# A change to a kernel

A Trainium2 kernel in Tile for eight cores. Each change is traced through the code before it is run; then its result is given, and at the end why.

## The inputs

From the reference program:

~~~python
D_MODEL = 1024
BATCH = 1
SEQ = 256
DEPTH = 2
N_A_LAYERS = DEPTH // 2
N_B_LAYERS = DEPTH - N_A_LAYERS
EPS = 1e-6
N_ADA = 6
MLSTM_HEADS = 4
MLSTM_QK_DIM = D_MODEL // (2 * MLSTM_HEADS)
MLSTM_V_DIM = D_MODEL // MLSTM_HEADS
MLSTM_CHUNK = 64
GATE_SOFTCAP = 15.0
MLSTM_QK_W = MLSTM_HEADS * MLSTM_QK_DIM
MLSTM_V_W = MLSTM_HEADS * MLSTM_V_DIM
MLSTM_PROJ = 2 * MLSTM_QK_W + MLSTM_V_W + D_MODEL + 2 * MLSTM_HEADS
FOX_HEADS = 8
FOX_HEAD_DIM = D_MODEL // FOX_HEADS
Q_BLOCK = 128
PEER_HEADS = 8
PEER_KEYS = 128
PEER_EXPERTS = PEER_KEYS * PEER_KEYS
PEER_QUERY_DIM = 256
PEER_HALF = PEER_QUERY_DIM // 2
PEER_TOPK = 16
PEER_TOKEN_CHUNK = 128
kernel_name = "yoco_mlstm_fox_peer_adaln"
F32 = jnp.float32
_drawn_inputs = setup_float32
def setup_float32(seed: int = 0) -> dict:
    key = jax.random.key(0)
    ks = jax.random.split(key, 26)
    D = D_MODEL
    s = D ** -0.5
    def nrm(k, shape, scale):
        return jax.random.normal(k, shape, F32) * scale
    def gain(k, shape):
        return 1.0 + 0.02 * jax.random.normal(k, shape, F32)
    return {
        "x": nrm(ks[0], (BATCH, SEQ, D), 1.0),
        "c": nrm(ks[1], (BATCH, D), 1.0),
        "ada_w": nrm(ks[2], (DEPTH, D, N_ADA * D), s),
        "ada_b": nrm(ks[3], (DEPTH, N_ADA * D), 0.02),
        "mix_norm": gain(ks[4], (DEPTH, D)),
        "ffn_norm": gain(ks[5], (DEPTH, D)),
        "a_w_in": nrm(ks[6], (N_A_LAYERS, D, MLSTM_PROJ), s),
        "a_b_i": nrm(ks[7], (N_A_LAYERS, MLSTM_HEADS), 0.1),
        "a_b_f": 3.0 + 3.0 * jax.random.uniform(ks[8], (N_A_LAYERS, MLSTM_HEADS), F32),
        "a_h_norm": gain(ks[9], (N_A_LAYERS, D)),
        "a_w_out": nrm(ks[10], (N_A_LAYERS, D, D), s),
        "kv_ada_w": nrm(ks[11], (D, 2 * D), s),
        "kv_ada_b": nrm(ks[12], (2 * D,), 0.02),
        "kv_norm": gain(ks[13], (D,)),
        "kv_w": nrm(ks[14], (D, 2 * D + FOX_HEADS), s),
        "kv_b_f": 2.0 + 0.5 * jax.random.normal(ks[15], (FOX_HEADS,), F32),
        "kv_k_norm": gain(ks[16], (FOX_HEAD_DIM,)),
        "b_w_qo": nrm(ks[17], (N_B_LAYERS, D, 2 * D), s),
        "b_q_norm": gain(ks[18], (N_B_LAYERS, FOX_HEAD_DIM)),
        "b_w_out": nrm(ks[19], (N_B_LAYERS, D, D), s),
        "peer_wq": nrm(ks[20], (DEPTH, D, PEER_HEADS * PEER_QUERY_DIM), s),
        "peer_subkeys": nrm(ks[21], (DEPTH, 2, PEER_KEYS, PEER_HALF), PEER_HALF ** -0.5),
        "peer_u": nrm(ks[22], (DEPTH, PEER_EXPERTS, D), s),
        "peer_v": nrm(ks[23], (DEPTH, PEER_EXPERTS, D), PEER_HEADS ** -0.5),
    }
def setup_float32(seed=0):
    import zlib
    import numpy as np
    out = dict(_drawn_inputs(seed))
    spreads = {}
    factors = {'a_b_i': 8.0,
     'a_h_norm': 3.208,
     'kv_ada_b': 4.393,
     'kv_norm': 6.573,
     'kv_k_norm': 7.718,
     'b_q_norm': 8.0}
    for name, (base, spread) in spreads.items():
        noise = np.random.default_rng([zlib.crc32(name.encode()), seed]).standard_normal(out[name].shape)
        drawn = base * np.exp(spread * noise) if base else spread * noise
        out[name] = __import__('jax').numpy.asarray(drawn.astype(out[name].dtype))
    for name, factor in factors.items():
        out[name] = (out[name] * factor).astype(out[name].dtype)
    return out
def setup_inputs():
    return {k: jnp.asarray(v).astype(jnp.bfloat16) for k, v in setup_float32(0).items()}
~~~

## The kernel

This version passes the check below. Parts that the changes do not touch are left out, as marked.

~~~python
import numpy as np
import concourse.bass as bass
import concourse.tile as tile
from concourse import mybir
F32 = mybir.dt.float32
BF = mybir.dt.bfloat16
U32 = mybir.dt.uint32
AF = mybir.ActivationFunctionType
OP = mybir.AluOpType
AX = mybir.AxisListType
EPS = 1e-6
T = 256
D = 1024
NEG = -1.0e30
ALL8 = ("core_a", "core_b", "hbm")
GROUPS = [list(range(8))]
def input_shard_spec():
    return {
        "peer_wq": (None, None, ALL8),
        "a_w_out": (None, None, ALL8),
        "b_w_out": (None, None, ALL8),
        "peer_u": (None, ALL8, None),
        "peer_v": (None, ALL8, None),
    }
def kernel(tc, ins, outs):
# ... lines 26 to 29 left out
    def ds(start, n):
        return bass.ds(start, n)
# ... lines 32 to 40 left out
    ):
        def bank(dtype=F32, n=512):
            return ps.tile([128, n], dtype, name="bank", tag="bank")
        def bankb(dtype=F32, n=512):
            return psb.tile([128, n], dtype, name="bankb", tag="bankb")
        def exchange(out_ap, in_ap, **kw):
            with tc.collective(replica_groups=GROUPS, shared_outs=[out_ap], sems=1) as cc:
                (recv,) = cc.sems
                inc = cc.remote_dma_broadcast_einops(out_ap, in_ap, remote_sem=recv, **kw)
                cc.wait_inc(recv, inc, acquire=[out_ap])
        SYNC = mybir.DependencyInfo(mybir.DependencyClass.Sync, mybir.DependencyReason.DATA)
        NOSYNC = mybir.DependencyInfo(mybir.DependencyClass.NoSync, mybir.DependencyReason.DATA)
        chain = [None]
        def load(out, in_, gate=None):
            i = sp.dma_start(out=out, in_=in_)
            if chain[0] is not None:
                tc.add_manual_dep(i.ins, chain[0].ins.name, NOSYNC, reason="order of the loads")
            if gate is not None:
                after(i, gate)
            chain[0] = i
            return i
        def after(later, earlier):
            tc.add_manual_dep(later.ins, earlier.ins.name, SYNC, reason="order of the transfers")
        act.preload_act_table_set("natural_log_exp_and_others")
        crow = cst.tile([8, 128], BF, name="crow")
        sp.dma_start(out=crow[:], in_=ins["c"].rearrange("a (k p) -> (a k) p", p=128))
        early = wts.tile([128, 16384], BF, name="early", tag="vw")
        stage_a = early[:, 14336:16384].rearrange("p (k n) -> p k n", k=8)
        adaw = ins["ada_w"]
        apid = act.partition_id()
        rows_a = cst.tile([2, 128], BF, name="rows_a")
        act.dma_start(out=rows_a[:], in_=ins["ada_b"][0, ds(apid * 256, 256)].rearrange("(k p) -> k p", p=128))
        sp.dma_start(out=stage_a, in_=adaw[0, :, ds(pid * 256, 256)].rearrange("(k p) n -> p k n", p=128))
        xin = early[:, 12288:14336].rearrange("p (b d) -> p b d", b=2)
        sp.dma_start(out=xin, in_=ins["x"][0].rearrange("(b p) d -> p b d", p=128))
        rows = cst.tile([56, 128], BF, name="rows")
        sp.dma_start(out=rows[0:16, :], in_=ins["mix_norm"].rearrange("l (k p) -> (l k) p", p=128))
        sp.dma_start(out=rows[16:32, :], in_=ins["ffn_norm"].rearrange("l (k p) -> (l k) p", p=128))
        sp.dma_start(out=rows[32:40, :], in_=ins["kv_norm"].rearrange("(k p) -> k p", p=128))
        sp.dma_start(out=rows[40:41, :], in_=ins["a_h_norm"][0, ds(pid * 128, 128)].rearrange("(k p) -> k p", p=128))
        sp.dma_start(out=rows[41:42, :], in_=ins["b_q_norm"][0].rearrange("(k p) -> k p", p=128))
        sp.dma_start(out=rows[42:43, :], in_=ins["kv_k_norm"].rearrange("(k p) -> k p", p=128))
        sp.dma_start(out=rows[43:44, :], in_=ins["kv_k_norm"].rearrange("(k p) -> k p", p=128))
        gb = cst.tile([1, 4], BF, name="gb")
        sp.dma_start(out=gb[:, 0:1], in_=ins["a_b_i"][0:1, ds(head, 1)])
# ... lines 86 to 90 left out
        ident = cst.tile([128, 128], BF, name="ident")
        identf = cst.tile([128, 128], F32, name="identf")
# ... lines 93 to 96 left out
        ones_b = cst.tile([128, 128], BF, name="ones_b")
        dve.memset(ones_b[:], 1.0)
        ones_ff = cst.tile([128, 128], F32, name="ones_ff")
        dve.memset(ones_ff[:], 1.0)
        ones_f = cst.tile([1, 256], F32, name="ones_f")
        dve.memset(ones_f[:], 1.0)
        epsc = cst.tile([128, 1], F32, name="epsc")
        dve.memset(epsc[:], EPS)
        maskT = cst.tile([128, 128], BF, name="maskT")
        maskQ = cst.tile([128, 128], BF, name="maskQ")
# ... lines 107 to 112 left out
        tri2 = cst.tile([128, 256], F32, name="tri2")
# ... lines 114 to 116 left out
        iota16 = cst.tile([128, 16], BF, name="iota16")
        pool.iota(iota16[:], pattern=[[1, 16]], base=0, channel_multiplier=0, allow_small_or_imprecise_dtypes=True)
        iota_j = cst.tile([128, 128, 16], BF, name="iota_j")
# ... lines 120 to 122 left out
        cf = cst.tile([128, 8], F32, name="cf")
        sg = cst.tile([128, 8], F32, name="sg")
        dve.tensor_copy(cf[:], pcc[:, 0:8])
        dve.tensor_scalar(sg[:], cf[:], -1.0, 80.0, op0=OP.mult, op1=OP.min)
        act.activation(sg[:], sg[:], AF.Exp)
        dve.tensor_scalar(sg[:], sg[:], 1.0, None, op0=OP.add)
        dve.reciprocal(sg[:], sg[:])
        dve.tensor_tensor(cf[:], cf[:], sg[:], op=OP.mult)
        def split3(dst, src, tmp_ap):
            for i in range(3):
                dve.tensor_copy(dst[:, :, i], src)
                if i < 2:
                    dve.tensor_tensor(src, src, dst[:, :, i], op=OP.subtract)
        csT = cst.tile([128, 8, 3], BF, name="csT")
        split3(csT, cf[:], sg)
        def matvec(blocks, nm):
            n = len(blocks)
            p = bank()
            for b, (sw, i) in enumerate(blocks):
                for k in range(8):
                    pe.matmul(p[:, b * 3:b * 3 + 3], lhsT=sw[:, k, i * 128:(i + 1) * 128], rhs=csT[:, k, :],
                              start=(k == 0), stop=(k == 7))
            o = cst.tile([128, n], F32, name=nm)
            dve.tensor_reduce(o[:], p[:, 0:3 * n].rearrange("p (b i) -> p b i", i=3), axis=AX.X, op=OP.add)
            return o
        bcol = bank()
        pe.matmul(bcol[:, 0:2], lhsT=rows_a[:], rhs=ident[0:2, 0:2], start=True, stop=True)
        bA = cst.tile([128, 2], F32, name="bA")
        act.copy(bA[:], bcol[:, 0:2])
        modA_s = matvec([(stage_a, 0), (stage_a, 1)], "modA_s")
        g_mod = dve.tensor_tensor(modA_s[:], modA_s[:], bA[:], op=OP.add)
        modA = cst.tile([128, 8, 2], F32, name="modA")
        exchange(modA[:], modA_s[:], repeat="R p f -> S p R f")
        NW = 642
        w_in = wts.tile([128, 8, NW], BF, name="w_in", tag="wmix")
        wsrc = ins["a_w_in"][0].rearrange("(k p) n -> p k n", p=128)
        for n0, src, n in ((640, head + 3072, 1), (641, head + 3076, 1), (0, head * 128, 128), (128, head * 128 + 512, 128),
                           (256, pid * 128 + 1024, 128), (384, head * 512 + 1152 - pid * 128, 128), (512, pid * 128 + 2048, 128)):
            load(w_in[:, :, n0:n0 + n], wsrc[:, :, ds(src, n)], g_mod)
        stage_b = early[:, 0:4096].rearrange("p (k n) -> p k n", k=8)
        load(out=stage_b, in_=adaw[0, :, ds(pid * 512 + 2048, 512)].rearrange("(k p) n -> p k n", p=128))
        stage_c = early[:, 4096:8192].rearrange("p (k n) -> p k n", k=8)
        load(out=stage_c, in_=adaw[1, :, ds(pid * 768, 512)].rearrange("(k p) n -> p k n", p=128))
        stage_d = early[:, 8192:12288].rearrange("p (k n) -> p k n", k=8)
        load(out=stage_d[:, :, 0:256], in_=adaw[1, :, ds(pid * 768 + 512, 256)].rearrange("(k p) n -> p k n", p=128))
        load(out=stage_d[:, :, 256:512], in_=ins["kv_ada_w"][:, ds(pid * 256, 256)].rearrange("(k p) n -> p k n", p=128))
        wout = []
        for l, nm in enumerate(("a_w_out", "b_w_out")):
            w = cst.tile([128, 8, 128], BF, name="w_out%d" % l)
            wout.append(w)
        def load_wout(l, nm):
            load(out=wout[l][:], in_=ins[nm][0].rearrange("(k p) n -> p k n", p=128))
        skr = [cst.tile([128, 2, 128], BF, name="skr%d" % l) for l in range(2)]
        def load_wq(l):
            load(out=skr[l][:], in_=ins["peer_subkeys"][l].rearrange("h k d -> k h d"))
            w = wts.tile([128, 8, 256], BF, name="wq", tag="wq")
            load(out=w[:], in_=ins["peer_wq"][l].rearrange("(k p) n -> p k n", p=128))
            return w
        def load_v(l, gate):
            w = wts.tile([128, 16, D], BF, name="vw", tag="vw")
            for q in range(4):
                load(w[:, q * 4:q * 4 + 4, :],
                     ins["peer_v"][l, q * 512:(q + 1) * 512, :].rearrange("(k p) n -> p k n", p=128), gate)
            return w
        def load_u(l):
            res = []
            for q in range(8):
                w = stg.tile([128, 2, D], BF, name="us", tag="stage")
                load(out=w[:], in_=ins["peer_u"][l, q * 256:(q + 1) * 256, :].rearrange("(k p) n -> p k n", p=128))
                res.append(w)
            return res
        wq0 = load_wq(0)
        load_wout(0, "a_w_out")
        us0 = load_u(0)
        xT0 = st.tile([128, 8, T], BF, name="xT0", tag="xs")
        xtp = []
        for tb in range(2):
            pt = bankb(BF, 1024)
            for k in range(8):
                pe.transpose(pt[:, k * 128:(k + 1) * 128], xin[:, tb, k * 128:(k + 1) * 128], ident[:])
            xtp.append(pt)
        ssx = tmp.tile([128, 2], F32, name="ssx", tag="ssx", bufs=1)
        for tb in range(2):
            sqx = st.tile([128, D], F32, name="sqx%d" % tb, tag=("hb", "za")[tb])
# ... lines 207 to 209 left out
            else:
                act.activation(sqx[:], xin[:, tb, :], AF.Square, accum_out=ssx[:, tb:tb + 1])
        def rstd_small(dst, src, n):
            act.activation(dst, src, AF.Ln, scale=1.0 / n, bias=epsc[:])
            act.activation(dst, dst, AF.Exp, scale=-0.5)
        rstd_small(ssx[:], ssx[:], D)
        r0p = bank()
        for tb in range(2):
            dg = tmp.tile([128, 128], F32, name="dg", tag="dg")
            dve.tensor_scalar(dg[:], identf[:], ssx[:, tb:tb + 1], None, op0=OP.mult)
            pe.matmul(r0p[:, tb * 128:(tb + 1) * 128], lhsT=ones_ff[:], rhs=dg[:], start=True, stop=True)
        r0 = tmp.tile([128, T], F32, name="r0", tag="rstd")
        dve.tensor_copy(r0[:], r0p[:, 0:T])
        for tb in range(2):
            (act.copy if tb else dve.tensor_copy)(xT0[:, :, tb * 128:(tb + 1) * 128],
                                                  xtp[tb][:].rearrange("p (k t) -> p k t", k=8))
        def rstd_from(ps_ap, n):
            r = tmp.tile([128, T], F32, name="rstd", tag="rstd")
            rstd_small(r[:], ps_ap, n)
            return r
        xh0 = st.tile([128, 8, T], F32, name="xh0", tag="hb")
# ... lines 231 to 234 left out
        cols = cst.tile([128, 56], F32, name="cols")
        act.copy(cols[:], pcol[:, 0:56])
        gbf = cst.tile([1, 4], F32, name="gbf")
        dve.tensor_copy(gbf[:, 0:3], gb[:, 0:3])
        gbc = cst.tile([128, 4], F32, name="gbc")
# ... lines 240 to 242 left out
        def gaincol(name, gain, sc):
            a = cst.tile([128, 8], F32, name=name)
            dve.scalar_tensor_tensor(a[:], in0=sc, scalar=1.0, in1=gain, op0=OP.add, op1=OP.mult)
            return a
        modA_f = modA[:].rearrange("p r f -> p (r f)")
        A_m0, sh_m0 = gaincol("A_m0", cols[:, 0:8], modA_f[:, 8:16]), modA_f[:, 0:8]
        xnhl = st.tile([128, 2, 8, T], BF, name="xnhl", tag="xn2")
        for k in range(8):
            x32 = tmp.tile([128, T], F32, name="x32", tag="x32")
# ... lines 252 to 255 left out
        def shift_out(wf, sh3, nm, m=128):
            p = bank()
            for k in range(8):
                pe.matmul(p[0:m, 0:3], lhsT=wf(k), rhs=sh3[:, k, :], start=(k == 0), stop=(k == 7))
            o = cst.tile([128, 1], F32, name=nm)
            dve.tensor_reduce(o[0:m, :], p[0:m, 0:3], axis=AX.X, op=OP.add)
            return o
        def proj3(dst, w, c0, l0, x):
            n = 0
            for a, b, c in ((w[0], 0, c0), (w[0], 1, c0), (w[1], 0, l0)):
                for k in range(8):
                    pe.matmul(dst, lhsT=a[:, k, c:c + 128], rhs=x[:, k, b, :], start=(n == 0), stop=(n == 23))
                    n += 1
        def publish(xo, window=None):
            hl = tmp.tile([128, 2, T], BF, name="hl", tag="hl", bufs=1)
            act.copy(hl[:, 0, :], xo[:])
            sqo = tmp.tile([128, T], F32, name="sqo", tag="sqk")
            act.activation(sqo[:], xo[:], AF.Square)
            dve.tensor_tensor(hl[:, 1, :], xo[:], hl[:, 0, :], op=OP.subtract)
            xall = st.tile([128, 8, 2, T], BF, name="xall", tag="xall")
            prow_ = bank()
            pe.matmul(prow_[0:1, 0:T], lhsT=ones_ff[:, 0:1], rhs=sqo[:], start=True, stop=True)
            ssr = tmp.tile([1, T], F32, name="ssr", tag="ssr", bufs=1)
            act.copy(ssr[:], prow_[0:1, 0:T])
            ssall = tmp.tile([8, T], F32, name="ssall", tag="ssall", bufs=1)
# ... lines 281 to 292 left out
            rcol = tmp.tile([128, 2], F32, name="rcol", tag="rcol")
            rstd_small(rcol[:], pr[:, T:T + 2], D)
            return xall, rstd_from(pr[:, 0:T], D), rcol
        def softplus_neg(src_ps, nm):
            t = tmp.tile([128, T], F32, name=nm, tag="sgt", bufs=1)
            dve.tensor_scalar(t[:], src_ps, -1.0, 40.0, op0=OP.mult, op1=OP.min)
            act.activation(t[:], t[:], AF.Exp)
            act.activation(t[:], t[:], AF.Ln, bias=1.0)
            return t
        def mix_out(zhl, nterm, w, gi, xo, window=None):
            zall = st.tile([128, 8, nterm, T], BF, name="zall", tag="za")
            exchange(zall[:], zhl[:, 0:nterm, :], repeat="R p h f -> S p R h f")
            if window is not None:
                window()
            py = bank()
            n = 0
            for k in range(8):
                for b in range(nterm):
                    pe.matmul(py[:, 0:T], lhsT=w[:, k, :], rhs=zall[:, k, b, :], start=(n == 0), stop=(n == 8 * nterm - 1))
                    n += 1
            xo2 = tmp.tile([128, T], F32, name="xo2", tag="xown")
            dve.scalar_tensor_tensor(xo2[:], in0=py[:, 0:T], scalar=gown[:, gi:gi + 1], in1=xo[:], op0=OP.mult, op1=OP.add)
            return xo2
        class PrepU:
            def __init__(self, us):
                self.us, self.n, self.uT = us, 0, None
            def to(self, n, eng=(0, 1)):
                if self.uT is None:
                    self.uT = wts.tile([128, 8, 2048], BF, name="uT", tag="uT")
                while self.n < n:
                    i = self.n
                    pt = bankb(BF, 1024)
                    for k in range(8):
                        pe.transpose(pt[:, k * 128:(k + 1) * 128], self.us[i // 2][:, i % 2, k * 128:(k + 1) * 128], ident[:])
                    (dve.tensor_copy, act.copy)[eng[i % len(eng)]](
                        self.uT[:, :, i * 128:(i + 1) * 128], pt[:].rearrange("p (k e) -> p k e", k=8))
                    self.n += 1
        def prep_wk(l, wq_t, A, sh3):
            skT = cst.tile([128, 2, 128], BF, name="skT%d" % l)
            skTf = tmp.tile([128, 2, 128], F32, name="skTf", tag="skTf", bufs=1)
            pt = bankb(BF, 1024)
            for p in range(2):
                pe.transpose(pt[:, p * 128:(p + 1) * 128], skr[l][:, p, :], ident[:])
            dve.tensor_copy(skT[:], pt[:, 0:256].rearrange("p (a k) -> p a k", a=2))
            dve.tensor_copy(skTf[:], skT[:])
            wqT = tmp.tile([128, 2, D], BF, name="wqT", tag="oi", bufs=1)
            for p in range(2):
                pt = bankb(BF, 1024)
                for k in range(8):
                    pe.transpose(pt[:, k * 128:(k + 1) * 128], wq_t[:, k, p * 128:(p + 1) * 128], ident[:])
                (dve.tensor_copy if p else act.copy)(wqT[:, p, :], pt[:])
            hi = wts.tile([128, 8, 256], BF, name="wk_hi%d" % l, tag="wk_hi")
            lo = wts.tile([128, 8, 256], BF, name="wk_lo%d" % l, tag="wk_lo") if l == 0 else None
            for k in range(8):
                pb = bank()
                for p in range(2):
                    pe.matmul(pb[:, p * 128:(p + 1) * 128], lhsT=wqT[:, p, k * 128:(k + 1) * 128], rhs=skT[:, p, :],
                              start=True, stop=True)
                act.activation(hi[:, k, :], pb[:, 0:256], AF.Identity, scale=A[:, k:k + 1])
                if lo is not None:
                    dve.scalar_tensor_tensor(lo[:, k, :], in0=pb[:, 0:256], scalar=A[:, k:k + 1], in1=hi[:, k, :],
                                             op0=OP.mult, op1=OP.subtract)
            cbc = cst.tile([128, 256], F32, name="cbc%d" % l)
            pc = bank()
            for p in range(2):
                c = shift_out(lambda k: wq_t[:, k, p * 128:(p + 1) * 128], sh3, "cq%d%d" % (l, p))
                cb = tmp.tile([128, 128], F32, name="cb", tag="dg")
                dve.tensor_copy(cb[:], c[:].to_broadcast([128, 128]))
                pe.matmul(pc[:, p * 128:(p + 1) * 128], lhsT=cb[:], rhs=skTf[:, p, :], start=True, stop=True)
            dve.tensor_copy(cbc[:], pc[:, 0:256])
            return hi, lo, cbc
        def zipped(*gens):
            gens = list(gens)
            while gens:
                gens = [g for g in gens if next(g, "end") != "end"]
        def peer(l, xo, wk, U, vw, A, sh, gi, window=None, loads=None, fill=None, fill_y=None):
            xall, r, rcol = publish(xo, window)
            hi, lo, cbc = wk() if callable(wk) else wk
            s = tmp.tile([128, 2, 256], F32, name="s", tag="s", bufs=1)
            terms = ((hi, 0), (hi, 1), (lo, 0)) if l == 0 else ((hi, 0),)
            for tb in range(2):
                psc = bank()
# ... lines 375 to 379 left out
                        n += 1
                i = dve.scalar_tensor_tensor(s[:, tb, :], in0=psc[:, 0:256], scalar=rcol[:, tb:tb + 1], in1=cbc[:],
                                             op0=OP.mult, op1=OP.add)
                if tb == 0 and loads is not None:
                    vw = loads(i)
            xn = st.tile([128, 8, T], BF, name="xn", tag="xs")
            for k in range(8):
                xk_ = tmp.tile([128, T], F32, name="xk_", tag="sqk")
                pool.tensor_tensor(xk_[:], xall[:, k, 0, :], r[:], op=OP.mult)
                act.activation(xn[:, k, :], xk_[:], AF.Identity, scale=A[:, k:k + 1], bias=sh[:, k:k + 1])
            ab = st.tile([128, 16, T], BF, name="ab", tag="hb")
            def dense(i2):
                U.to(i2 * 2 + 2, (1,))
                pa = bankb()
                for ii in range(2):
                    i = i2 * 2 + ii
                    for k in range(8):
                        pe.matmul(pa[:, ii * T:(ii + 1) * T], lhsT=U.uT[:, k, i * 128:(i + 1) * 128], rhs=xn[:, k, :],
                                  start=(k == 0), stop=(k == 7))
                act.activation(ab[:, i2 * 2:i2 * 2 + 2, :], pa[:].rearrange("p (a t) -> p a t", a=2), AF.Gelu)
            top = tmp.tile([128, 2, 2, 16], F32, name="top", tag="top", bufs=1)
            topi = tmp.tile([128, 2, 2, 16], U32, name="topi", tag="topi", bufs=1)
            best = tmp.tile([128, 2, 16], F32, name="best", tag="best", bufs=1)
            posi = tmp.tile([128, 2, 16], U32, name="posi", tag="posi", bufs=1)
            pk = tmp.tile([128, 3, 2, 16], F32, name="pk", tag="pk", bufs=1)
            pos_u = tmp.tile([128, 2, 2, 16], U32, name="pos_u", tag="pos_u", bufs=1)
            pos_b = tmp.tile([128, 2, 2, 16], BF, name="pos_b", tag="pos_b", bufs=1)
            top_b = tmp.tile([128, 2, 2, 16], BF, name="top_b", tag="top_b", bufs=1)
            def top16(vals, out, outi, w):
                dve.max(out[:, 0:8], vals)
                yield
                rest = tmp.tile([128, w], F32, name="rest", tag="rest" if w == 256 else "resth", bufs=1 if w == 256 else 3)
                dve.match_replace(rest[:], out[:, 0:8], vals, -3.0e38)
                yield
                dve.max_index(outi[:, 0:8], out[:, 0:8], vals)
                yield
                dve.max(out[:, 8:16], rest[:])
                yield
                dve.max_index(outi[:, 8:16], out[:, 8:16], rest[:])
                yield
            def half(tb, p):
                return top16(s[:, tb, p * 128:(p + 1) * 128], top[:, tb, p, :], topi[:, tb, p, :], 128)
            def pairs(tb):
                cand = tmp.tile([128, 16, 16], F32, name="cand", tag="cand", bufs=1)
                dve.tensor_tensor(cand[:], top[:, tb, 0, :].unsqueeze(2).to_broadcast([128, 16, 16]),
                                  top[:, tb, 1, :].unsqueeze(1).to_broadcast([128, 16, 16]), op=OP.add)
                yield
                yield from top16(cand[:].rearrange("p a b -> p (a b)"), best[:, tb, :], posi[:, tb, :], 256)
            def lookup(tb):
# ... lines 429 to 437 left out
                for a in range(2):
                    oh = tmp.tile([128, 16, 16], BF, name="oh", tag="oh")
# ... lines 440 to 450 left out
            gt = tmp.tile([128, 2, 16], F32, name="gt", tag="gt", bufs=1)
            zs = tmp.tile([128, 2], F32, name="zs", tag="zs", bufs=1)
# ... lines 453 to 472 left out
            pks = tmp.tile([16, 3, T], BF, name="pks", tag="pks", bufs=1)
# ... lines 474 to 476 left out
            sel = tmp.tile([128, 3, 32], BF, name="sel", tag="sel", bufs=1)
# ... lines 478 to 480 left out
            hb = st.tile([128, 2, 16, 128], BF, name="hb", tag="xn2")
            xo2 = tmp.tile([128, T], F32, name="xo2", tag="xown")
            gs2 = st.tile([128, 2, 8, 16, 16], BF, name="gs2", tag="za")
            gr2 = st.tile([128, 2, 8, 16, 16], BF, name="gr2", tag="xall")
            ypart2 = st.tile([128, 2, 8, 128], BF, name="ypart2", tag="xs")
            def onehot(nm, a, t0):
                o = tmp.tile([128, 128, 16], BF, name=nm, tag=nm, bufs=2 if nm == "oj" else 1)
                dve.tensor_tensor(o[:], sel[:, a, t0:t0 + 16].unsqueeze(1).to_broadcast([128, 128, 16]), iota_j[:],
                                  op=OP.is_equal)
                return o
            def gated(o, t0):
                dve.tensor_tensor(o[:], o[:], sel[:, 2, t0:t0 + 16].unsqueeze(1).to_broadcast([128, 128, 16]), op=OP.mult)
            def gates(hf, oj, oi):
                gs = gs2[:, hf]
                for t4 in range(4):
                    pg = bank()
                    for t in range(4):
                        pe.matmul(pg[:, t * 128:(t + 1) * 128], lhsT=oj[:, :, t4 * 4 + t], rhs=oi[:, :, t4 * 4 + t],
                                  start=True, stop=True)
                    dst = gs.rearrange("p s i t -> p (s i) t")[:, :, t4 * 4:t4 * 4 + 4]
                    src = pg[:].rearrange("p (t i) -> p i t", t=4)
                    (act.copy if t4 % 2 else dve.tensor_copy)(dst, src)
                exchange(gr2[:, hf], gs, rearrange="R p S i t -> S p R i t")
# ... lines 504 to 517 left out
            for hf in range(2):
# ... lines 519 to 528 left out
                yrecv = st.tile([128, 8, 128], BF, name="yrecv", tag="yr", bufs=2)
# ... lines 530 to 550 left out
        for tb in range(2):
# ... lines 552 to 555 left out
        qT = tmp.tile([128, T], F32, name="qT", tag="qT", bufs=1)
        kT = tmp.tile([128, T], F32, name="kT", tag="kT", bufs=1)
        act.activation(qT[:], pq[:, 0:T], AF.Copy, scale=128.0 ** -0.5)
        dve.tensor_copy(kT[:], pk_[:, 0:T])
        G4 = tmp.tile([128, 2, 2], F32, name="G4", tag="G4", bufs=1)
        dve.tensor_tensor(G4[:], pgt[:, 0:4].rearrange("p (b c) -> p b c", b=2), gbc[:, 0:2].unsqueeze(1).to_broadcast([128, 2, 2]), op=OP.add)
        dve.tensor_scalar(G4[:], G4[:], 300.0, None, op0=OP.min)
        act.activation(G4[:], G4[:], AF.Exp, scale=2.0 / 15.0)
        dve.tensor_scalar(G4[:], G4[:], 1.0, None, op0=OP.add)
        dve.reciprocal(G4[:], G4[:])
        dve.tensor_scalar(G4[:], G4[:], -30.0, 15.0, op0=OP.mult, op1=OP.add)
        spc = tmp.tile([128, 2], F32, name="spc", tag="spc", bufs=1)
        act.activation(spc[:], G4[:, :, 1], AF.Exp, scale=-1.0)
        act.activation(spc[:], spc[:], AF.Ln, bias=1.0)
        spb = tmp.tile([128, 2, 128], F32, name="spb", tag="spb", bufs=1)
        dve.tensor_copy(spb[:], spc[:].unsqueeze(2).to_broadcast([128, 2, 128]))
        vS = tmp.tile([128, 2, 256], F32, name="vS", tag="s", bufs=1)
        for sb in range(2):
            pv = bank()
            for b in range(2):
                for k in range(8):
                    pe.matmul(pv[:, 0:256], lhsT=xnhl[:, b, k, sb * 128:(sb + 1) * 128], rhs=w_in[:, k, 256:512],
                              start=(b == 0 and k == 0), stop=(b == 1 and k == 7))
            (act.copy if sb else dve.tensor_copy)(vS[:, sb, :], pv[:, 0:256])
        par = bank()
        pe.matmul(par[0:1, 0:T], lhsT=spc[:, 0:1], rhs=tri2[:], start=True, stop=False)
        pe.matmul(par[0:1, 128:T], lhsT=spc[:, 1:2], rhs=tri2[:, 0:128], start=False, stop=False)
        pe.matmul(par[0:1, 0:128], lhsT=G4[:, 0, 0:1], rhs=identf[:], start=False, stop=False)
# ... lines 584 to 590 left out
        R = st.tile([1, 3, T], F32, name="R", tag="hb")
        dve.tensor_copy(R[:, 0, :], par[0:1, 0:T])
        dve.tensor_tensor_scan(R[:, 1, :], R[:, 0, :], R[:, 0, :], 0.0, op0=OP.max, op1=OP.max)
        dve.tensor_scalar(R[:, 2, :], R[:, 1, :], -1.0, None, op0=OP.mult)
        acol = tmp.tile([128, 2], F32, name="acol", tag="acol", bufs=1)
        act.copy(acol[:], pac[:, 0:2])
        po = bank()
        for b in range(2):
            for k in range(8):
                pe.matmul(po[:, 0:T], lhsT=w_in[:, k, 512:640], rhs=xnhl[:, b, k, :],
                          start=(b == 0 and k == 0), stop=(b == 1 and k == 7))
        Pm = tmp.tile([128, 2, T], F32, name="Pm", tag="Pm", bufs=1)
        pSs = []
        for sb in range(2):
            t0 = sb * 128
            pS = bank()
            pe.matmul(pS[:, 0:T - t0], lhsT=kT[:, t0:t0 + 128], rhs=qT[:, t0:T], start=True, stop=True)
            pSs.append(pS)
        lo = softplus_neg(po[:, 0:T], "lo")
        for sb in range(2):
            t0 = sb * 128
            n = T - t0
            pw = bank()
            pe.matmul(pw[:, 0:n], lhsT=ones_f[0:1, 0:128], rhs=R[0:1, 2, t0:T], start=True, stop=False)
            pe.matmul(pw[:, 0:128], lhsT=ident[:], rhs=maskT[:], start=False, stop=True)
            W = tmp.tile([128, T], F32, name="W", tag="W", bufs=1)
            act.activation(W[:, 0:n], pw[:, 0:n], AF.Exp, bias=acol[:, sb:sb + 1])
            dve.tensor_tensor(Pm[:, sb, t0:T], pSs[sb][:, 0:n], W[:, 0:n], op=OP.mult)
        pfl = bank()
        pe.matmul(pfl[:, 0:T], lhsT=spb[:, 0, :], rhs=tri2[:], start=True, stop=False)
        pe.matmul(pfl[:, 128:T], lhsT=spb[:, 1, :], rhs=tri2[:, 0:128], start=False, stop=False)
        pe.matmul(pfl[:, 0:T], lhsT=ones_f[0:1, 0:128], rhs=R[0:1, 2, :], start=False, stop=True)
        floor_b = tmp.tile([128, T], F32, name="floor_b", tag="cand", bufs=1)
        act.activation(floor_b[:], pfl[:, 0:T], AF.Exp)
        modB_s = matvec([(stage_b, i) for i in range(4)] + [(stage_c, i) for i in range(4)] + [(stage_d, i) for i in range(4)],
                        "modB_s")
        dve.tensor_tensor(modB_s[:], modB_s[:], cols[:, 44:56], op=OP.add)
        modB = cst.tile([128, 8, 12], F32, name="modB")
        exchange(modB[:], modB_s[:], repeat="R p f -> S p R f")
        pden, pnum, pnum2 = bank(), bank(), bank()
        for dst, w0, w1 in ((pden, ones_ff[:], ones_ff[:]), (pnum, vS[:, 0, 0:128], vS[:, 1, 0:128]),
                            (pnum2, vS[:, 0, 128:256], vS[:, 1, 128:256])):
            pe.matmul(dst[:, 0:T], lhsT=w0, rhs=Pm[:, 0, :], start=True, stop=False)
            pe.matmul(dst[:, 128:T], lhsT=w1, rhs=Pm[:, 1, 128:T], start=False, stop=True)
        Dn = tmp.tile([128, T], F32, name="Dn", tag="rest", bufs=1)
# ... lines 636 to 638 left out
        nsq = tmp.tile([128, 2, T], F32, name="nsq", tag="oj")
        act.activation(nsq[:, 0, :], pnum[:, 0:T], AF.Square)
        n2 = tmp.tile([128, T], F32, name="n2", tag="x32")
        dve.tensor_copy(n2[:], pnum2[:, 0:T])
        dve.tensor_tensor(nsq[:, 1, :], n2[:], n2[:], op=OP.mult)
        pms = bank()
        for e in range(2):
            pe.matmul(pms[:, 0:T], lhsT=ones_ff[:], rhs=nsq[:, e, :], start=(e == 0), stop=(e == 1))
        dve.scalar_tensor_tensor(Dn[:], in0=pms[:, 0:T], scalar=1.0 / 256.0, in1=Dn[:], op0=OP.mult, op1=OP.add)
        act.activation(Dn[:], Dn[:], AF.Ln)
        dve.scalar_tensor_tensor(Dn[:], in0=Dn[:], scalar=0.5, in1=lo[:], op0=OP.mult, op1=OP.add)
        act.activation(Dn[:], Dn[:], AF.Exp, scale=-1.0)
        z32 = tmp.tile([128, T], F32, name="z32", tag="x32")
        z = tmp.tile([128, 2, T], BF, name="z", tag="z", bufs=1)
        dve.scalar_tensor_tensor(z32[:], in0=pnum[:, 0:T], scalar=cols[:, 40:41], in1=Dn[:], op0=OP.mult, op1=OP.mult)
        act.copy(z[:, 0, :], z32[:])
        dve.tensor_tensor(z[:, 1, :], z32[:], z[:, 0, :], op=OP.subtract)
        mod0 = cst.tile([128, 32], F32, name="mod0")
        mod1 = cst.tile([128, 48], F32, name="mod1")
        modk = cst.tile([128, 16], F32, name="modk")
        dve.tensor_copy(mod0[:].rearrange("p (r f) -> p r f", r=8), modB[:, :, 0:4])
        dve.tensor_copy(mod1[:].rearrange("p (r f) -> p r f", r=8), modB[:, :, 4:10])
        dve.tensor_copy(modk[:].rearrange("p (r f) -> p r f", r=8), modB[:, :, 10:12])
        A_f0, sh_f0 = gaincol("A_f0", cols[:, 16:24], mod0[:, 16:24]), mod0[:, 8:16]
        A_m1, sh_m1 = gaincol("A_m1", cols[:, 8:16], mod1[:, 8:16]), mod1[:, 0:8]
        A_f1, sh_f1 = gaincol("A_f1", cols[:, 24:32], mod1[:, 32:40]), mod1[:, 24:32]
        A_kv, sh_kv = gaincol("A_kv", cols[:, 32:40], modk[:, 8:16]), modk[:, 0:8]
        vpid = dve.partition_id()
        gown = cst.tile([128, 4], F32, name="gown")
        for i, g in enumerate((mod0[:, 0:8], mod0[:, 24:32], mod1[:, 16:24], mod1[:, 40:48])):
            dve.tensor_copy(gown[:, i:i + 1], g[:, ds(vpid, 1)])
        xo0 = tmp.tile([128, T], F32, name="xo0", tag="xown")
        dve.tensor_copy(xo0[:], xT0[:, ds(vpid, 1), :].rearrange("p a t -> p (a t)"))
        def shsplit(nm, sh):
            s32 = tmp.tile([128, 8], F32, name="s32" + nm, tag="s32")
            dve.tensor_copy(s32[:], sh)
            o = cst.tile([128, 8, 3], BF, name="sh3" + nm)
            split3(o, s32[:], None)
            return o
        sh3_f0, sh3_m1, sh3_f1, sh3_kv = shsplit("f0", sh_f0), shsplit("m1", sh_m1), shsplit("f1", sh_f1), shsplit("kv", sh_kv)
        U0 = PrepU(us0)
        wk0 = []
        x1 = mix_out(z, 2, wout[0], 0, xo0, lambda: wk0.append(prep_wk(0, wq0, A_f0, sh3_f0)))
        late = {}
        def loads0(gate):
            vw = load_v(0, gate)
            wf = wts.tile([128, 8, 514], BF, name="wf", tag="wmix")
            ksrc = ins["kv_w"].rearrange("(k p) n -> p k n", p=128)
            qsrc = ins["b_w_qo"][0].rearrange("(k p) n -> p k n", p=128)
            for n0, src, c, n in ((0, ksrc, pid * 128, 128), (128, ksrc, pid * 128 + 1024, 128), (256, ksrc, pid + 2048, 1),
                                  (258, qsrc, pid * 128, 128), (386, qsrc, pid * 128 + 1024, 128)):
                load(out=wf[:, :, n0:n0 + n], in_=src[:, :, ds(c, n)])
            load_wout(1, "b_w_out")
            late["wq1"] = load_wq(1)
            late["U1"] = PrepU(load_u(1))
            late["wf"] = wf
            return vw
        def fill0(step):
            wf = late["wf"]
            if step == 0:
                late["fhi"] = wts.tile([128, 8, 514], BF, name="fhi", tag="fhi")
                late["flo"] = wts.tile([128, 8, 256], BF, name="flo", tag="wk_lo")
            for k in range(step * 2, step * 2 + 2):
                for c0, c1, A, l0 in ((0, 257, A_kv, 0), (258, 514, A_m1, 128)):
                    act.activation(late["fhi"][:, k, c0:c1], wf[:, k, c0:c1], AF.Identity, scale=A[:, k:k + 1])
                    dve.scalar_tensor_tensor(late["flo"][:, k, l0:l0 + 128], in0=wf[:, k, c0:c0 + 128], scalar=A[:, k:k + 1],
                                             in1=late["fhi"][:, k, c0:c0 + 128], op0=OP.mult, op1=OP.subtract)
        def fill_y0():
            wf = late["wf"]
            wsl = lambda c0, n=128: (lambda k: wf[:, k, c0:c0 + n])
            c_f = shift_out(wsl(256, 1), sh3_kv, "c_f", 1)
            late["c"] = [shift_out(wsl(0), sh3_kv, "c_k"), shift_out(wsl(258), sh3_m1, "c_q"),
                         shift_out(wsl(128), sh3_kv, "c_v"), shift_out(wsl(386), sh3_m1, "c_o")]
            fb = cst.tile([1, 1], F32, name="fb")
            dve.tensor_tensor(fb[:], c_f[0:1, :], gbf[0:1, 2:3], op=OP.add)
            pfb = bank()
            pe.matmul(pfb[:, 0:1], lhsT=ones_f[0:1, 0:128], rhs=fb[:], start=True, stop=True)
            late["fbc"] = cst.tile([128, 1], F32, name="fbc")
            dve.tensor_copy(late["fbc"][:], pfb[:, 0:1])
        x2 = peer(0, x1, wk0[0], U0, None, A_f0, sh_f0, 1, window=lambda: U0.to(10), loads=loads0, fill=fill0, fill_y=fill_y0)
        U1 = late["U1"]
        fhi, flo = late["fhi"], late["flo"]
        c_k, c_q, c_v, c_o = late["c"]
        xall, r1, rcol1 = publish(x2, lambda: U1.to(8))
        qk = []
        for nm, w0, l0 in (("fk", 0, 0), ("fq", 258, 128)):
            pp = bank()
            proj3(pp[:, 0:T], (fhi, flo), w0, l0, xall)
            qk.append(pp)
            if nm == "fk":
                pf = bank()
                for tb in range(2):
# ... lines 731 to 733 left out
        def head_in(nm, pp, cc_):
            o32 = tmp.tile([128, T], F32, name=nm, tag={"fk": "kT", "fq": "qT"}[nm], bufs=1)
            i = dve.tensor_tensor(o32[:], pp[:, 0:T], r1[:], op=OP.mult)
            sq = tmp.tile([128, T], F32, name="sqh", tag="sqk")
            act.activation(sq[:], o32[:], AF.Square, bias=cc_[:, 0:1])
            dve.tensor_scalar(o32[:], o32[:], cc_[:, 0:1], None, op0=OP.add)
            return o32, sq, i
        def head_norm(o32, sq, gcol, sc):
            pms = bank()
            pe.matmul(pms[:, 0:T], lhsT=ones_ff[:], rhs=sq[:], start=True, stop=True)
            rr = rstd_from(pms[:, 0:T], 128.0)
            gc = cst.tile([128, 1], F32, name="gc%d" % gcol)
            dve.tensor_scalar(gc[:], cols[:, gcol:gcol + 1], sc, None, op0=OP.mult)
            dve.scalar_tensor_tensor(o32[:], in0=o32[:], scalar=gc[:, 0:1], in1=rr[:], op0=OP.mult, op1=OP.mult)
        fk, sqk, g_v = head_in("fk", qk[0], c_k)
        vw1 = load_v(1, g_v)
        f0 = tmp.tile([128, 2], F32, name="f0", tag="f0", bufs=1)
        f1 = tmp.tile([128, 2], F32, name="f1", tag="spc", bufs=1)
# ... lines 752 to 758 left out
        fbb = tmp.tile([128, 2, 128], F32, name="fbb", tag="spb", bufs=1)
# ... lines 760 to 766 left out
        vT = tmp.tile([128, T], BF, name="vT", tag="vT", bufs=1)
        v32 = tmp.tile([128, T], F32, name="v32", tag="x32")
        dve.tensor_tensor(v32[:], pv[:, 0:T], r1[:], op=OP.mult)
        dve.tensor_scalar(vT[:], v32[:], c_v[:, 0:1], None, op0=OP.add)
        po = bank()
# ... lines 772 to 774 left out
        for tb in range(2):
# ... lines 776 to 783 left out
        fv = tmp.tile([128, 2, 128], BF, name="fv", tag="fv", bufs=1)
        pvt = bankb(BF, 1024)
        for sb in range(2):
            pe.transpose(pvt[:, sb * 128:(sb + 1) * 128], vT[:, sb * 128:(sb + 1) * 128], ident[:])
        PT = tmp.tile([128, 2, T], BF, name="PT1", tag="Pm", bufs=1)
        mx = tmp.tile([128, 2], F32, name="mx", tag="mx")
        sm = tmp.tile([128, 2], F32, name="sm", tag="sm")
        Ps = [tmp.tile([128, T], BF, name="P", tag="P") for tb in range(2)]
        for tb in range(2):
# ... lines 793 to 796 left out
        o32 = tmp.tile([128, T], F32, name="o32", tag="x32")
        for tb in range(2):
# ... lines 799 to 803 left out
        for tb in range(2):
# ... lines 805 to 809 left out
        lo = softplus_neg(o32[:], "lo1")
# ... lines 811 to 814 left out
        z1 = tmp.tile([128, 2, T], BF, name="z1", tag="z", bufs=1)
# ... lines 816 to 818 left out
        def window1():
            wk1.append(prep_wk(1, late["wq1"], A_f1, sh3_f1))
            U1.to(16)
        x4 = peer(1, x3, lambda: wk1[0], U1, vw1, A_f1, sh_f1, 3, window=window1)
        fin_s = tmp.tile([128, 2, 128], BF, name="fin_s", tag="fin_s", bufs=1)
        pfin = bank()
        for tb in range(2):
            pe.transpose(pfin[:, tb * 128:(tb + 1) * 128], x4[:, tb * 128:(tb + 1) * 128], identf[:])
        act.copy(fin_s[:], pfin[:, 0:T].rearrange("p (a e) -> p a e", a=2))
        fin = st.tile([128, 2, 8, 128], BF, name="fin", tag="xs")
# ... lines 829 to 831 left out
~~~

## The check

Each version is built for the chip and then run in the instruction-level simulator with its race detector on. The run must end, and the outputs must be finite and agree with the reference within bounds. A version can fail by a data race, a semaphore race, a deadlock, NaN or inf, wrong values, a read of memory that it has not written, or a refusal by the build. The simulator fills memory that was never written with NaN and refuses most reads of bytes that still belong to an earlier tile. Tile gives a tile its slot at its first write; tiles of one tag take their slots in the order in which the code first writes them, while other ready work may be reordered; a deadlock over slots is found when the kernel is built.

## Change 1, to the kernel above

~~~diff
--- before.py
+++ after.py
@@ -64,7 +64,7 @@
         act.preload_act_table_set("natural_log_exp_and_others")
         crow = cst.tile([8, 128], BF, name="crow")
         sp.dma_start(out=crow[:], in_=ins["c"].rearrange("a (k p) -> (a k) p", p=128))
-        early = wts.tile([128, 16384], BF, name="early", tag="vw")
+        early = wts.tile([128, 16384], BF, name="early", tag="uT")
         stage_a = early[:, 14336:16384].rearrange("p (k n) -> p k n", k=8)
         adaw = ins["ada_w"]
         apid = act.partition_id()
@@ -142,14 +142,16 @@
                 for k in range(8):
                     pe.matmul(p[:, b * 3:b * 3 + 3], lhsT=sw[:, k, i * 128:(i + 1) * 128], rhs=csT[:, k, :],
                               start=(k == 0), stop=(k == 7))
-            o = cst.tile([128, n], F32, name=nm)
-            dve.tensor_reduce(o[:], p[:, 0:3 * n].rearrange("p (b i) -> p b i", i=3), axis=AX.X, op=OP.add)
-            return o
+            def total():
+                o = cst.tile([128, n], F32, name=nm)
+                dve.tensor_reduce(o[:], p[:, 0:3 * n].rearrange("p (b i) -> p b i", i=3), axis=AX.X, op=OP.add)
+                return o
+            return total
         bcol = bank()
         pe.matmul(bcol[:, 0:2], lhsT=rows_a[:], rhs=ident[0:2, 0:2], start=True, stop=True)
         bA = cst.tile([128, 2], F32, name="bA")
         act.copy(bA[:], bcol[:, 0:2])
-        modA_s = matvec([(stage_a, 0), (stage_a, 1)], "modA_s")
+        modA_s = matvec([(stage_a, 0), (stage_a, 1)], "modA_s")()
         g_mod = dve.tensor_tensor(modA_s[:], modA_s[:], bA[:], op=OP.add)
         modA = cst.tile([128, 8, 2], F32, name="modA")
         exchange(modA[:], modA_s[:], repeat="R p f -> S p R f")
@@ -185,11 +187,23 @@
                      ins["peer_v"][l, q * 512:(q + 1) * 512, :].rearrange("(k p) n -> p k n", p=128), gate)
             return w
         def load_u(l):
+            src = ins["peer_u"][l].rearrange("(k p) n -> p k n", p=128)
             res = []
+            if l == 0:
+                w = wts.tile([128, 16, D], BF, name="us0", tag="vw")
+                for q in range(4):
+                    load(w[:, q * 4:q * 4 + 4, :], src[:, q * 4:q * 4 + 4, :])
+                return [w[:, i, :] for i in range(16)]
             for q in range(8):
-                w = stg.tile([128, 2, D], BF, name="us", tag="stage")
-                load(out=w[:], in_=ins["peer_u"][l, q * 256:(q + 1) * 256, :].rearrange("(k p) n -> p k n", p=128))
-                res.append(w)
+                if q % 4 < 2:
+                    w = stg.tile([128, 2, D], BF, name="us", tag="stage")
+                elif q % 4 == 2:
+                    big = st.tile([128, 4, D], BF, name="usb", tag="hb")
+                    w = big[:, 0:2]
+                else:
+                    w = big[:, 2:4]
+                load(w[:, :, :], src[:, q * 2:q * 2 + 2, :])
+                res += [w[:, 0, :], w[:, 1, :]]
             return res
         wq0 = load_wq(0)
         load_wout(0, "a_w_out")
@@ -323,7 +337,7 @@
                     i = self.n
                     pt = bankb(BF, 1024)
                     for k in range(8):
-                        pe.transpose(pt[:, k * 128:(k + 1) * 128], self.us[i // 2][:, i % 2, k * 128:(k + 1) * 128], ident[:])
+                        pe.transpose(pt[:, k * 128:(k + 1) * 128], self.us[i][:, k * 128:(k + 1) * 128], ident[:])
                     (dve.tensor_copy, act.copy)[eng[i % len(eng)]](
                         self.uT[:, :, i * 128:(i + 1) * 128], pt[:].rearrange("p (k e) -> p k e", k=8))
                     self.n += 1
@@ -382,6 +396,7 @@
                                              op0=OP.mult, op1=OP.add)
                 if tb == 0 and loads is not None:
                     vw = loads(i)
+            U.to(16)
             xn = st.tile([128, 8, T], BF, name="xn", tag="xs")
             for k in range(8):
                 xk_ = tmp.tile([128, T], F32, name="xk_", tag="sqk")
@@ -570,13 +585,14 @@
         spb = tmp.tile([128, 2, 128], F32, name="spb", tag="spb", bufs=1)
         dve.tensor_copy(spb[:], spc[:].unsqueeze(2).to_broadcast([128, 2, 128]))
         vS = tmp.tile([128, 2, 256], F32, name="vS", tag="s", bufs=1)
-        for sb in range(2):
+        def value(sb):
             pv = bank()
             for b in range(2):
                 for k in range(8):
                     pe.matmul(pv[:, 0:256], lhsT=xnhl[:, b, k, sb * 128:(sb + 1) * 128], rhs=w_in[:, k, 256:512],
                               start=(b == 0 and k == 0), stop=(b == 1 and k == 7))
             (act.copy if sb else dve.tensor_copy)(vS[:, sb, :], pv[:, 0:256])
+        value(0)
         par = bank()
         pe.matmul(par[0:1, 0:T], lhsT=spc[:, 0:1], rhs=tri2[:], start=True, stop=False)
         pe.matmul(par[0:1, 128:T], lhsT=spc[:, 1:2], rhs=tri2[:, 0:128], start=False, stop=False)
@@ -594,11 +610,7 @@
         dve.tensor_scalar(R[:, 2, :], R[:, 1, :], -1.0, None, op0=OP.mult)
         acol = tmp.tile([128, 2], F32, name="acol", tag="acol", bufs=1)
         act.copy(acol[:], pac[:, 0:2])
-        po = bank()
-        for b in range(2):
-            for k in range(8):
-                pe.matmul(po[:, 0:T], lhsT=w_in[:, k, 512:640], rhs=xnhl[:, b, k, :],
-                          start=(b == 0 and k == 0), stop=(b == 1 and k == 7))
+        value(1)
         Pm = tmp.tile([128, 2, T], F32, name="Pm", tag="Pm", bufs=1)
         pSs = []
         for sb in range(2):
@@ -606,7 +618,6 @@
             pS = bank()
             pe.matmul(pS[:, 0:T - t0], lhsT=kT[:, t0:t0 + 128], rhs=qT[:, t0:T], start=True, stop=True)
             pSs.append(pS)
-        lo = softplus_neg(po[:, 0:T], "lo")
         for sb in range(2):
             t0 = sb * 128
             n = T - t0
@@ -622,11 +633,12 @@
         pe.matmul(pfl[:, 0:T], lhsT=ones_f[0:1, 0:128], rhs=R[0:1, 2, :], start=False, stop=True)
         floor_b = tmp.tile([128, T], F32, name="floor_b", tag="cand", bufs=1)
         act.activation(floor_b[:], pfl[:, 0:T], AF.Exp)
-        modB_s = matvec([(stage_b, i) for i in range(4)] + [(stage_c, i) for i in range(4)] + [(stage_d, i) for i in range(4)],
-                        "modB_s")
-        dve.tensor_tensor(modB_s[:], modB_s[:], cols[:, 44:56], op=OP.add)
-        modB = cst.tile([128, 8, 12], F32, name="modB")
-        exchange(modB[:], modB_s[:], repeat="R p f -> S p R f")
+        po = bank()
+        for b in range(2):
+            for k in range(8):
+                pe.matmul(po[:, 0:T], lhsT=w_in[:, k, 512:640], rhs=xnhl[:, b, k, :],
+                          start=(b == 0 and k == 0), stop=(b == 1 and k == 7))
+        lo = softplus_neg(po[:, 0:T], "lo")
         pden, pnum, pnum2 = bank(), bank(), bank()
         for dst, w0, w1 in ((pden, ones_ff[:], ones_ff[:]), (pnum, vS[:, 0, 0:128], vS[:, 1, 0:128]),
                             (pnum2, vS[:, 0, 128:256], vS[:, 1, 128:256])):
@@ -644,6 +656,8 @@
         pms = bank()
         for e in range(2):
             pe.matmul(pms[:, 0:T], lhsT=ones_ff[:], rhs=nsq[:, e, :], start=(e == 0), stop=(e == 1))
+        modB_f = matvec([(stage_b, i) for i in range(4)] + [(stage_c, i) for i in range(4)] + [(stage_d, i) for i in range(4)],
+                        "modB_s")
         dve.scalar_tensor_tensor(Dn[:], in0=pms[:, 0:T], scalar=1.0 / 256.0, in1=Dn[:], op0=OP.mult, op1=OP.add)
         act.activation(Dn[:], Dn[:], AF.Ln)
         dve.scalar_tensor_tensor(Dn[:], in0=Dn[:], scalar=0.5, in1=lo[:], op0=OP.mult, op1=OP.add)
@@ -652,7 +666,13 @@
         z = tmp.tile([128, 2, T], BF, name="z", tag="z", bufs=1)
         dve.scalar_tensor_tensor(z32[:], in0=pnum[:, 0:T], scalar=cols[:, 40:41], in1=Dn[:], op0=OP.mult, op1=OP.mult)
         act.copy(z[:, 0, :], z32[:])
+        modB_s = modB_f()
+        dve.tensor_tensor(modB_s[:], modB_s[:], cols[:, 44:56], op=OP.add)
+        modB = cst.tile([128, 8, 12], F32, name="modB")
+        exchange(modB[:], modB_s[:], repeat="R p f -> S p R f")
         dve.tensor_tensor(z[:, 1, :], z32[:], z[:, 0, :], op=OP.subtract)
+        U0 = PrepU(us0)
+        U0.to(8)
         mod0 = cst.tile([128, 32], F32, name="mod0")
         mod1 = cst.tile([128, 48], F32, name="mod1")
         modk = cst.tile([128, 16], F32, name="modk")
@@ -669,16 +689,13 @@
             dve.tensor_copy(gown[:, i:i + 1], g[:, ds(vpid, 1)])
         xo0 = tmp.tile([128, T], F32, name="xo0", tag="xown")
         dve.tensor_copy(xo0[:], xT0[:, ds(vpid, 1), :].rearrange("p a t -> p (a t)"))
-        def shsplit(nm, sh):
-            s32 = tmp.tile([128, 8], F32, name="s32" + nm, tag="s32")
-            dve.tensor_copy(s32[:], sh)
-            o = cst.tile([128, 8, 3], BF, name="sh3" + nm)
-            split3(o, s32[:], None)
-            return o
-        sh3_f0, sh3_m1, sh3_f1, sh3_kv = shsplit("f0", sh_f0), shsplit("m1", sh_m1), shsplit("f1", sh_f1), shsplit("kv", sh_kv)
-        U0 = PrepU(us0)
-        wk0 = []
-        x1 = mix_out(z, 2, wout[0], 0, xo0, lambda: wk0.append(prep_wk(0, wq0, A_f0, sh3_f0)))
+        s32 = tmp.tile([128, 4, 8], F32, name="s32", tag="s32", bufs=1)
+        sh3 = cst.tile([128, 4, 8, 3], BF, name="sh3")
+        for i, sh in enumerate((sh_f0, sh_m1, sh_f1, sh_kv)):
+            dve.tensor_copy(s32[:, i, :], sh)
+        split3(sh3[:].rearrange("p a b c -> p (a b) c"), s32[:].rearrange("p a b -> p (a b)"), None)
+        sh3_f0, sh3_m1, sh3_f1, sh3_kv = sh3[:, 0], sh3[:, 1], sh3[:, 2], sh3[:, 3]
+        x1 = mix_out(z, 2, wout[0], 0, xo0)
         late = {}
         def loads0(gate):
             vw = load_v(0, gate)
@@ -715,7 +732,11 @@
             pe.matmul(pfb[:, 0:1], lhsT=ones_f[0:1, 0:128], rhs=fb[:], start=True, stop=True)
             late["fbc"] = cst.tile([128, 1], F32, name="fbc")
             dve.tensor_copy(late["fbc"][:], pfb[:, 0:1])
-        x2 = peer(0, x1, wk0[0], U0, None, A_f0, sh_f0, 1, window=lambda: U0.to(10), loads=loads0, fill=fill0, fill_y=fill_y0)
+        wk0 = []
+        def window0():
+            wk0.append(prep_wk(0, wq0, A_f0, sh3_f0))
+            U0.to(12)
+        x2 = peer(0, x1, lambda: wk0[0], U0, None, A_f0, sh_f0, 1, window=window0, loads=loads0, fill=fill0, fill_y=fill_y0)
         U1 = late["U1"]
         fhi, flo = late["fhi"], late["flo"]
         c_k, c_q, c_v, c_o = late["c"]
~~~

### Trace

1. Hunks in order.
 - `early` moves from `tag="vw"` to `tag="uT"` in `wts` (32 KiB per partition).
 - `matvec` returns a closure `total`; the PSUM bank `p` stays live until it is called.
 - `load_u(0)` fills one tile `us0`, `tag="vw"`, [128,16,1024]. `load_u(1)` fills four `stage` tiles and two `usb` tiles [128,4,1024], pool `st`, `tag="hb"`. Both return 16 two-dimensional slices.
 - `PrepU.to` indexes `self.us[i]`.
 - `peer` gains `U.to(16)` after the score loop.
 - `vS` becomes `value(sb)`, with the second call later; `po`/`lo` move after `floor_b`.
 - The modB matmuls move after `pms`; its reduce and exchange move after `z[:, 0, :]`; `U0.to(8)` follows.
 - `shsplit` becomes one `s32`/`sh3` pair.
 - `prep_wk(0)` moves into `window0` with `U0.to(12)`.

2. `early` in tag `uT`. Its readers are the `stage_a` matmuls, the `xin` transposes and squares, and the matmuls of `modB_f = matvec(...)`. The next `uT` tile is first written in `U0.to(8)`, which follows `modB_f` in the code. The late `modB_f()` reads only the bank `p`. Tile holds the first copy into `uT` behind those matmuls, none of which needs U0. Closed.

3. `matvec` closure. With 12 blocks it writes `p[:, 0:36]`, inside one bank, and each block ends its k loop before the next opens. On trn2 a later `first_mm` clears the bits of the whole bank × quadrant, but a finished block receives no further matmul, so its data stays. The next PSUM tile after the reduce is in `U0.to(8)`, which uses `bankb`. `modA_s` calls the closure at once with `()`. Closed.

4. `us0` contents. The old row for stage tile q, slot k, partition p is q*256 + k*128 + p. The new view `(k p) n -> p k n` gives chunk i the rows i*128 + p. For i = 0, 7 and 15 these are rows 0, 896 and 1920 up in both forms. `self.us[i][:, k*128:(k+1)*128]` is [128,128]. For l = 1, q = 2 gives `big[:, 0:2]` for chunks 4 and 5, and q = 3 gives `big[:, 2:4]` for chunks 6 and 7. Indices agree.

5. Tag `vw`: `us0`, then the peer_v tile of `load_v(0, gate)`. Does the load wait on transposes traced after it? `loads(i)` runs at `tb == 0`, when U0 stands at 12 if `publish` calls its window (that line is left out). Chunks 12..15 are transposed by the new `U.to(16)`. Those transposes need `bankb` slots, `us0` and `uT`, all independent of the peer_v load. Other ready work may pass the waiting load. Since `U.to(16)` uses eng (0, 1) and writes only `uT`, it also does not need `ab`. Closed: the wait ends.

6. Tag `hb`: first writes in code order. `sqx0`, `xh0`, `R`, then in peer 0 `loads(i)` calls `loads0`, which runs `late["U1"] = PrepU(load_u(1))`. There `usb` for q = 2 (call it A) and `usb` for q = 6 (call it B) are first written by `load`. Only afterwards does peer 0 reach `ab = st.tile([128, 16, T], BF, name="ab", tag="hb")`, whose first write is the Gelu in `dense`. So the order is A, B, `ab`.

7. Who releases A? Its readers are the U1 transposes of chunks 4..7. The first call on U1 is `publish(x2, lambda: U1.to(8))`, after `x2 = peer(0, ...)`. Who releases B? Chunks 12..15, the last of them read in `window1`, in layer 1.

8. Can the U1 transposes run early, out of code order? Each takes a `bankb` tile, `pt = bankb(BF, 1024)`, and so does each dense of layer 0, `pa = bankb()`. One tag is first written in code order, so the `pt` of chunk 4 of U1 comes after every `pa` of layer 0, and those are released only after `act.activation(ab[...], pa..., AF.Gelu)`. The evacuation also needs `uT`, whose tile for U1 follows U0's; U0's is read by every dense matmul. Hence a U1 transpose of A needs `ab` of layer 0 written.

9. How many `hb` slots are there? No `hb` tile passes `bufs`, so the default of `st` applies; that line is left out.
 - With one slot, B waits on A, A waits on chunks 4..7 of U1, these wait on the layer 0 denses, these wait on `ab`, and `ab` waits behind B. A cycle.
 - With two slots, A and B sit together and `ab` waits for A's release, which waits on `ab`. Still a cycle.
 - With three slots it would run.

10. Could the default be three? The printed tags of `st` take per slot: xs 4 KiB, hb 8, za 8, xn2 8, xall 8, which is 36 KiB; three slots make 108 KiB, plus `yr` 2×2 = 4, so 112. Single slots of `wts` are vw 32, uT 32, wmix 642×16 = 10272 bytes, wq 4, wk_hi 4, wk_lo 4, fhi 514×16 = 8224 bytes: about 94 KiB. Then `iota_j` 4 KiB and `oj` 2×4 KiB make about 218 KiB, past the roughly 208 KiB that the Trainium skill on SBUF gives as usable. So three slots cannot have been in the passing version. `yrecv` passing `bufs=2` also suggests, without showing it, that the default is not two, so one is likely. Followed to failure.

11. Did the earlier code have this cycle? It held all of U1 in `stage`, a tag that `ab` does not use, and U0's dense transposes freed `stage` slots. The `hb` use is what ties the U1 loads to `ab`.

12. Remaining places. `value(1)` writes `vS[:, 1, :]` before `pnum` reads `vS[:, 1, 0:128]`. `lo` is written before `in1=lo[:]`. `sh3` is split over 32 columns by VectorE, with `s32` filled by four copies first; `sh3[:, 0]` is [128,8,3], as `shift_out` indexes. `wk0` is filled in `window0`, and `hi, lo, cbc = wk() if callable(wk) else wk` runs after `publish`; the call of the window inside it is left out. No earlier fault appears.

13. Weighing. The slot cycle of steps 6 to 10 does not depend on timing, because the order within `hb` and within `bankb` is the code's. It is met while the kernel is built, before any value is computed. The forecast is a deadlock over the `hb` slots between `usb` and layer 0's `ab`.

Verdict before the run: it deadlocks (chance of passing: 4 in 100).

### Result

The version deadlocked.

~~~text
concourse.bass_interp.DeadlockException: Deadlock detected!
Tile bankb_1242 (needed by I-1243, InstMatmult from kernel.py::412) is waiting for a slot of tag 'bankb' (without tag= or offset=, a tile's tag is its name) of pool 'psb' (bufs=3); all of that tag's slots are held by bankb_1119, bankb_1137, bankb_1155.
Tile us_1010 (needed by I-1011, InstDMACopy from kernel.py::55) is waiting for a slot of tag 'stage' of pool 'stg' (bufs=2); all of that tag's slots are held by us_1003, us_1005.
If the tiles on a line above must be live at the same time, raise bufs= for their tag or give some of them another tag.
Core 0, ins I-1013, InstDMACopy from kernel.py::55 deadlocked waiting for instruction I-1011, InstDMACopy from kernel.py::55 to start in instruction I-1013
Core 0, ins I-1015, InstDMACopy from kernel.py::55 deadlocked waiting for instruction I-1013, InstDMACopy from kernel.py::55 to start in instruction I-1015
Core 0, ins I-1136, InstActivation from kernel.py::414 deadlocked waiting for instruction I-1015, InstDMACopy from kernel.py::55 to start in instruction I-1136
Core 0, ins I-1154, InstActivation from kernel.py::414 deadlocked waiting for instruction I-1136, InstActivation from kernel.py::414 to start in instruction I-1154
Core 0, ins I-1154, InstActivation from kernel.py::414 deadlocked waiting for instruction I-1015, InstDMACopy from kernel.py::55 to start in instruction I-1154
Core 0, ins I-1172, InstActivation from kernel.py::414 deadlocked waiting for instruction I-1154, InstActivation from kernel.py::414 to start in instruction I-1172
Core 0, ins I-1226, InstActivation from kernel.py::475 deadlocked waiting for instruction I-1172, InstActivation from kernel.py::414 to start in instruction I-1226
Core 0, ins I-1239, InstTensorReduce from kernel.py::477 deadlocked waiting for instruction I-1226, InstActiva
~~~

## Trying a fix

Steps 6 to 8 find the order, but the message closes the cycle through `stage`, not `hb`. Tag `stage` has 2 slots. `us_1003` and `us_1005` hold q = 0 and 1 of layer 1; `us_1010` is q = 4, load I-1011. I-1013 (q = 5) and I-1015 (q = 6, first write of the second `usb`) follow through `chain`. I-1136 is the first Gelu into layer 0's `ab`, later in tag `hb`, so it waits for I-1015. The three `bankb` tiles stay held, and U1's transposes, which alone free `stage`, come after them. The new `tag="hb"` in `load_u` set this off. The tail of the message is cut. The `usb` tiles must be first written after `ab`; tracing `load_u(1)` after `peer(0, ...)` ensures that whatever the slot count of `hb`.

~~~diff
--- before.py
+++ after.py
@@ -708,5 +708,4 @@
             load_wout(1, "b_w_out")
             late["wq1"] = load_wq(1)
-            late["U1"] = PrepU(load_u(1))
             late["wf"] = wf
             return vw
@@ -738,5 +737,5 @@
             U0.to(12)
         x2 = peer(0, x1, lambda: wk0[0], U0, None, A_f0, sh_f0, 1, window=window0, loads=loads0, fill=fill0, fill_y=fill_y0)
-        U1 = late["U1"]
+        U1 = PrepU(load_u(1))
         fhi, flo = late["fhi"], late["flo"]
         c_k, c_q, c_v, c_o = late["c"]
~~~

Layer 0's `ab` now precedes both `usb` tiles. Even with one `hb` slot, the first waits only for `ab`'s readers, `U1.to(8)` frees it and two `stage` tiles, and `window1` frees the second before layer 1's `ab`. No tile grows, so space is unchanged. The main risk is a left-out `hb` tile in the attention, which would wait for the second `usb` too early; a fault hidden behind this one is the other. Passing is more likely than not. Chance of passing: 77 in 100.

The patched version passed the check.

The pass confirms that tracing `load_u(1)` after `peer(0, ...)` removes the deadlock; it does not show the slot count of `hb`, and the patched version was not run on a chip. It cures the fault by moving all eight loads behind layer 0 in the code, the first two `stage` loads included, although those two need no slot that layer 0 frees; the pass does not show when they are issued. "Through `stage`, not `hb`" is too narrow: the cycle also runs through `hb`, where I-1136 waits for I-1015 by the order of first writes. "The `usb` tiles must be first written after `ab`" holds of both only with one `hb` slot; with two or more, only the second must be.

## Why change 1 failed

The deciding rule, from the check's statement, is that tiles of one tag are first written in code order; a load held in `chain` by a slot of another tag therefore holds back every later tile of its own tag. Before the change all eight layer 1 loads used `stage` alone. Those past its two slots waited as well, but took no `hb` slot ahead of `ab`.

On a chip. The build stops while the instructions are being ordered, so no program exists and nothing reaches a chip.

The trace in hindsight. Steps 6 to 8 decided it: `usb` stands before `ab` in `hb`, and U1's transposes stand behind layer 0's denses. The link that stopped first was missed: `stage` blocks at q = 4, so the second `usb` is never reached.

Step 9 is false in "With three slots it would run" and "A and B sit together": the loads stop at q = 4 whatever the count of `hb`. Step 11 is false in "It held all of U1 in `stage`": two slots hold two of eight tiles.

Step 10's exclusion of three slots was therefore not needed; its conclusion of one slot rested on a left-out default, which neither the message nor the pass shows. Step 13's "over the `hb` slots" is off as well: the slot waits that the message lists are in `stage` and `bankb`, and in `hb` it is the order of first writes that holds `ab` back. Step 5 holds: the peer_v loads got past `vw`, since later chained loads hold `stage`.

To carry over. When prefetch loads borrow the tag of a tile that the current layer writes later, follow those loads and every earlier load in their chain, and count the slots of each: if any of them waits for work behind that later tile, the order within the tag closes a cycle.
